# A change to a kernel

A Trainium2 kernel in Tile. Each change is traced through the code before it is run; then its result is given, and at the end why.

## The inputs

From the reference program:

~~~python
D_MODEL = 1024
BATCH = 1
SEQ = 512
DEPTH = 2
HEAD_DIM = 64
BRANCH_WIDTH = D_MODEL // 4
N_HEADS = BRANCH_WIDTH // HEAD_DIM
N_BRANCHES = 5
DIFF_QK_DIM = HEAD_DIM // 2
DIL_PATTERNS = ((128, 1), (512, 4), (2048, 16))
S5_GROUP = 16
S5_GROUPS = BRANCH_WIDTH // S5_GROUP
S5_STATE = 64
S5_DT_MIN = 1e-3
S5_DT_MAX = 1e-1
CMP_BLOCK = 32
CMP_STRIDE = 16
CMP_HIDDEN = 256
SLC_BLOCK = 64
N_SELECT = 16
WINDOW = 512
MEM_LEN = 256
MEM_HEADS = 4
ROPE_THETA = 10000.0
Q_BLOCK = 128
G_BLOCK = 64
RMS_EPS = 1e-6
NEG_INF = -1e30
FORCE_SCORE = 1e9
IN_SIZES = (BRANCH_WIDTH, BRANCH_WIDTH, BRANCH_WIDTH, BRANCH_WIDTH,
            BRANCH_WIDTH, BRANCH_WIDTH, BRANCH_WIDTH, BRANCH_WIDTH,
            BRANCH_WIDTH, BRANCH_WIDTH,
            BRANCH_WIDTH, HEAD_DIM, HEAD_DIM, HEAD_DIM, HEAD_DIM, HEAD_DIM, HEAD_DIM,
            3 * N_HEADS, BRANCH_WIDTH,
            MEM_HEADS * HEAD_DIM, MEM_HEADS * HEAD_DIM)
IN_COLS = sum(IN_SIZES)
~~~

The reference program's inputs, by name, type and shape:

~~~text
x: float32 [1, 512, 1024]
mem: float32 [1, 256, 1024]
norm_g: float32 [2, 1024]
w_in: float32 [2, 1024, 3980]
diff_lambda: float32 [2, 4, 32]
diff_subln_g: float32 [2, 64]
s5_lambda_re: float32 [2, 16, 64]
s5_lambda_im: float32 [2, 16, 64]
s5_log_dt: float32 [2, 16]
s5_b_re: float32 [2, 16, 64, 16]
s5_b_im: float32 [2, 16, 64, 16]
s5_c_re: float32 [2, 16, 16, 64]
s5_c_im: float32 [2, 16, 16, 64]
s5_d: float32 [2, 16, 16]
w_glu: float32 [2, 256, 512]
b_glu: float32 [2, 512]
nsa_pe: float32 [2, 2, 32, 64]
nsa_w1: float32 [2, 2, 2048, 256]
nsa_w2: float32 [2, 2, 256, 64]
mem_norm_g: float32 [2, 1024]
w_mem_kv: float32 [2, 1024, 512]
w_merge: float32 [2, 1024, 5120]
b_merge: float32 [2, 5120]
w_branch: float32 [2, 5, 256, 1024]
w_out: float32 [2, 1024, 1024]
final_g: float32 [1024]
~~~

## The kernel

This version passes the check below. Parts that the changes do not touch are left out, as marked.

~~~python
import math
from contextlib import ExitStack
import numpy as np
import concourse.bass as bass
import concourse.tile as tile
from concourse import mybir
F32 = mybir.dt.float32
F32R = mybir.dt.float32r
AF = mybir.ActivationFunctionType
ALU = mybir.AluOpType
AX = mybir.AxisListType
L = 2
D = 1024
S = 512
KD = D // 128
BW = 256
HD = 64
NH = 4
MEM = 256
EPS = 1e-6
NEG = -1e30
# ... lines 22 to 29 stand in the diff
RG = {'acc': 3, 'sc': 3, 'o': 2}
AL = {'pt': 'sc', 'ms': 'sc'}
CPACE = 800
SPARE = 1
LAT = 100
# ... lines 35 to 38 left out
RANK = {'att': 1, 'cmp': 1, 'rec': 2, 'ch': 3, 'proj': 4, 'trunk': 5, 'mem': 6}
# ... lines 40 to 49 left out
_OFF = dict(zip(_NAMES, np.concatenate([[0], np.cumsum(_SIZES)[:-1]]).tolist()))
_TURN = np.arange(64).reshape(2, 2, 16).transpose(1, 0, 2).reshape(64)
def _unit_columns():
    u = {}
    ar = np.arange
    for n in ("a_q", "a_k", "a_v", "a_z", "b_v", "b_z", "c_u", "c_z", "d_z", "e_q", "e_z"):
        for i in range(2):
            u[f"{n}{i}"] = _OFF[n] + 128 * i + ar(128)
# ... lines 58 to 61 left out
    u["dk1"] = np.concatenate([_OFF["d_kc"] + ar(64), _OFF["d_vc"] + ar(64)])
    u["dv"] = np.concatenate([_OFF["d_vs"] + ar(64), _OFF["d_vw"] + ar(64)])
    return u
_WIN = _unit_columns()
_UIDX = {n: i for i, n in enumerate(_WIN)}
# ... lines 67 to 76 left out
_COLS = {}
_NCOL = 0
def _add_col(name, n):
    global _NCOL
    _COLS[name] = (_NCOL, n)
    _NCOL += n
for _l in range(L):
    _add_col(f"norm_g{_l}", 8)
    _add_col(f"mem_g{_l}", 8)
# ... lines 86 to 92 stand in the diff
_add_col("li", 16)
_add_col("ldt", 16)
_NKEEP = _NCOL
_NCONST = 906
for _l in range(L):
    _add_col(f"dl{_l}", 128)
def _layouts(p):
    f = np.float32
    def kmaj(w):
        k, m = w.shape[0] // 128, w.shape[1]
        return np.ascontiguousarray(w.reshape(k, 128, m).transpose(1, 0, 2).reshape(128, k * m))
# ... lines 104 to 111 stand in the diff
        cols[:, o:o + n] = a
    for l in range(L):
        w_in = p["w_in"][l]
        for n, c in _WIN.items():
# ... lines 116 to 119 left out
        for n in range(5):
            for j in range(2):
                w = p["w_branch"][l, n][:, 512 * j:512 * j + 512].reshape(2, 128, 4, 128).transpose(1, 2, 0, 3)
                wu[l, _UIDX[f"branch{2 * n + j}"]] = w.reshape(128, 1024)
# ... lines 124 to 128 left out
        for kv in range(2):
            w1 = kmaj(p["nsa_w1"][l, kv]).reshape(128, 16, 256)
            for j in range(4):
                wu[l, _UIDX[f"cmp{kv * 4 + j}"]] = w1[:, 4 * j:4 * j + 4].reshape(128, 1024)
            w2 = p["nsa_w2"][l, kv]
            w2u[l, :, 128 * kv:128 * kv + 128] = kmaj(w2 if kv else w2[:, _TURN])
            pe = p["nsa_pe"][l, kv].reshape(16, 128).T
# ... lines 136 to 154 stand in the diff
    put("li", p["s5_lambda_im"].reshape(16, 128).T)
    put("ldt", np.repeat(p["s5_log_dt"].reshape(16, 2), 64, axis=1).T)
    def rope_tables(half):
        inv = (f(10000.0) ** (-np.arange(half, dtype=f) / f(half))).astype(f)
        ang = (np.arange(S, dtype=f)[:, None] * inv[None, :]).astype(f).astype(np.float64)
# ... lines 160 to 167 left out
    dist = 384 + pq - np.arange(S)[None, :]
    causal = np.where(dist >= 0, 0.0, NEG).astype(f)
    mult = ((dist >= 0) & (dist <= 128)) * 1 + ((dist >= 0) & (dist % 4 == 0) & (dist <= 512)) * 1 + ((dist >= 0) & (dist % 16 == 0)) * 1
# ... lines 171 to 173 left out
    consts = np.zeros((128, _NCONST), f)
    consts[:, 0:512] = causal
    consts[:, 512:640] = cm.reshape(128, 128)
# ... lines 177 to 180 left out
    for g in range(2):
        consts[:8, 770 + 4 * g:774 + 4 * g] = (r >> g)[:, None] == np.arange(4)[None, :]
    consts[:8, 778:906] = (r & 1)[:, None] == (np.arange(128) // 64)[None, :]
    return {
# ... lines 185 to 191 stand in the diff
class _Engine:
    def __init__(self, eng, ready, clock, per, fixed):
        self.eng, self.ready, self.clock, self.per, self.fixed = eng, ready, clock or self, per, fixed
        self.now = 0.0
    def __getattr__(self, name):
        def call(out, *args, **kw):
# ... lines 198 to 204 left out
            if self.eng is not None:
                getattr(self.eng, name)(out, *args, **kw)
        return call
    def cost(self, name, n, out, args):
        return self.fixed + n * (165 if ALU.pow in args else self.per * (1.5 if name == "tensor_tensor_scan" else 1))
# ... lines 210 to 215 left out
class _Queue(_Engine):
    moved = 0.0
    def dma_start(self, out, src):
        self.now = max(self.now, self.clock.now, self.ready.get(src.tensor.name, 0.0)) + (480 if out.shape[0] == 128 else 650)
        self.moved = max(self.moved, self.now + 680) + math.prod(out.shape) * 4 / 360
        self.ready[out.tensor.name] = self.moved + 920
        if self.eng is not None:
            self.eng.dma_start(out, src)
class _Later:
    def __init__(self, eng, ops):
        self.eng, self.ops = eng, ops
# ... lines 227 to 231 left out
class _Streams:
    def __init__(self, clock):
        self.clock, self.alive = clock, []
    def start(self, gen, rank):
        s = _Stream(gen, rank)
        at = next((i for i, x in enumerate(self.alive) if x.rank > rank), len(self.alive))
# ... lines 238 to 268 left out
        self.free = [(0.0, i) for i in range(count)]
    def take(self, name, dt=F32):
        yield lambda: self.free
        t, i = self.free.pop(0)
        yield t
        x = self.pool.tile([128, self.width], dt, tag=f"{self.tag}{i}", name=name)
        self.held[x.tensor.name] = i
        return x
    def give(self, x, when=0.0):
        self.free.append((when, self.held.pop(x.tensor.name)))
        self.free.sort()
class _Arena(_Ring):
# ... lines 281 to 283 left out
    def room(self, n, spare=0):
        def cond():
            if len(self.free) - self.asked < n + spare:
                return False
            self.asked += n
            return True
        return cond
# ... lines 291 to 297 left out
def _trace(ctx, tc, A, plan):
# ... lines 299 to 302 left out
    T = _Tensor(None if dry else nc.tensor, ready, None, 0.42, 0)
    V = _Engine(None if dry else nc.vector, ready, T, 1.042, 68)
    AC = _Engine(None if dry else nc.scalar, ready, T, 0.834, 90)
    G = _Engine(None if dry else nc.gpsimd, ready, T, 2.39, 30)
    SY = _Queue(None if dry else nc.sync, ready, T, 0, 450)
    streams = _Streams(T)
    spawn = streams.start
# ... lines 310 to 314 left out
    dr = pool("spill", space=bass.MemoryType.DRAM)
    psum = pool("psum", space=PS)
    uid = [0]
    def nm(s):
        uid[0] += 1
        return f"{s}_{uid[0]}"
    arena = _Arena(work, NSLOT)
# ... lines 322 to 324 left out
    def take(ring, dt=F32):
        return rings[AL.get(ring, ring)].take(nm(ring), dt)
    def give(ring, x, when=0.0):
        r = rings[AL.get(ring, ring)]
        if x.tensor.name not in r.held:
            r = next(y for y in rings.values() if x.tensor.name in y.held)
        r.give(x, when)
    def slot(s, dt=F32):
        arena.asked -= 1
        t, i = arena.free.pop(0)
        x = work.tile([128, 512], dt, tag=f"slot{i}", name=nm(s))
        arena.held[x.tensor.name] = i
        return x
    def slots(n, s, dt=F32R):
        return [slot(s, dt) for _ in range(n)]
    def free(*ts):
        for t in ts:
            if isinstance(t, (list, tuple)):
                free(*t)
            else:
                arena.give(t, T.now)
    def at(*ts):
        return max(at(*t) if isinstance(t, (list, tuple)) else ready.get(t.tensor.name, 0.0) for t in ts)
    def small(w, tag, dt=F32):
        return sm.tile([128, w], dt, tag=tag, name=nm(tag), bufs=8 if w <= 16 else 2)
    R = {}
    def need(*keys):
        return lambda: all(k in R for k in keys)
    def join(*ss):
        return lambda: all(s.done for s in ss)
# ... lines 355 to 358 left out
    ident = cst[:, 640:768]
# ... lines 360 to 363 left out
    def col(name, i=0, n=1):
        o, _ = _COLS[name]
        return cols[:, o + i:o + i + n]
    def split(hi, lo, src, eng=None):
# ... lines 368 to 371 left out
    def weights_in():
        for i, key in enumerate(plan):
            yield need(("memT", 0)) if i >= AHEAD else need(("x", min(i // 2, 2)))
            name, l, u, c, n = key
            raw = yield from take("raw")
            src = A[name][l] if u is None else A[name][l, u]
            SY.dma_start(raw[:, :n], src[:, c:c + n])
            loading.append((key, raw))
    def weights_hi():
        for key in plan:
            yield lambda: loading
            _, raw = loading.pop(0)
# ... lines 384 to 388 left out
    def weights_lo():
        for key in plan:
            yield lambda: copied
            raw, hi, lo = copied.pop(0)
# ... lines 393 to 398 left out
    def part(name, l, u, c, n=512):
        key = (name, l, u, c, n)
        if dry:
            order.append(key)
# ... lines 403 to 405 left out
            G.now += 1250
# ... lines 407 to 409 left out
        yield at(hi, lo)
# ... lines 411 to 414 left out
    def blocks(l, name, use, pace=0, after=None):
        for j in range(2):
            p = yield from part("wu", l, _UIDX[name], 512 * j)
            for i in range(4):
                c = slice(128 * i, 128 * i + 128)
                if after is not None:
# ... lines 421 to 424 left out
                yield T.now + (pace if i == 3 else 0)
    def mm3(out, a, b, start, stop):
        T.matmul(out, a[0], b[0], start=start, stop=False)
        T.matmul(out, a[0], b[1], start=False, stop=False)
# ... lines 429 to 435 stand in the diff
        scratch = slot("s5")
        ops = []
        v, g = _Later(V, ops), _Later(G, ops)
        used = [0]
        def t16(tag):
            used[0] += C16
            return scratch[:, used[0] - C16:used[0]]
        lr, li, ldt = col("lr", 0, 16), col("li", 0, 16), col("ldt", 0, 16)
        eb = t16("e")
        v.memset(eb, math.e)
        dt_ = t16("dt")
# ... lines 447 to 453 stand in the diff
        v.tensor_scalar(kk, th, 2.0 / math.pi, MAGIC, ALU.mult, ALU.add)
        v.tensor_scalar(kk, kk, MAGIC, None, ALU.subtract)
        r = t16("r")
        c1 = 1.5703125
        c2 = 4.83751296997e-4
        c3 = math.pi / 2 - c1 - float(np.float32(c2))
        v.scalar_tensor_tensor(r, kk, -c1, th, ALU.mult, ALU.add)
        v.scalar_tensor_tensor(r, kk, -float(np.float32(c2)), r, ALU.mult, ALU.add)
        v.scalar_tensor_tensor(r, kk, -c3, r, ALU.mult, ALU.add)
        m4 = t16("m4")
        v.tensor_scalar(m4, kk, 0.25, MAGIC, ALU.mult, ALU.add)
        v.tensor_scalar(m4, m4, MAGIC, -4.0, ALU.subtract, ALU.mult)
        v.tensor_add(m4, m4, kk)
        am = t16("am")
        v.tensor_scalar(am, m4, -1.0, None, ALU.mult)
        v.tensor_max(am, am, m4)
        qc, qs = t16("qc"), t16("qs")
        v.tensor_scalar(qc, am, -1.0, 1.0, ALU.mult, ALU.add)
        v.tensor_scalar(qs, am, -1.0, 2.0, ALU.mult, ALU.add)
        v.tensor_mul(qs, qs, m4)
        r2, ps, pc = t16("r2"), t16("ps"), t16("pc")
        v.tensor_mul(r2, r, r)
        v.tensor_scalar(ps, r2, 1.0 / 362880, -1.0 / 5040, ALU.mult, ALU.add)
        for c in (1.0 / 120, -1.0 / 6):
            v.tensor_mul(ps, ps, r2)
            v.tensor_scalar(ps, ps, c, None, ALU.add)
        v.tensor_mul(ps, ps, r2)
        v.tensor_mul(ps, ps, r)
        v.tensor_add(ps, ps, r)
        v.tensor_scalar(pc, r2, -1.0 / 3628800, 1.0 / 40320, ALU.mult, ALU.add)
        for c in (-1.0 / 720, 1.0 / 24, -0.5):
            v.tensor_mul(pc, pc, r2)
# ... lines 486 to 492 stand in the diff
        v.tensor_sub(cs, cs, t)
# ... lines 494 to 503 stand in the diff
        v.reciprocal(den, den)
        zr, zi = s5p["zr"], s5p["zi"]
        v.tensor_mul(zr, nr, lr)
        v.tensor_mul(t, ni, li)
        v.tensor_add(zr, zr, t)
        v.tensor_mul(zr, zr, den)
        v.tensor_mul(zi, ni, lr)
# ... lines 511 to 516 stand in the diff
        free(scratch)
    hb, hg, lam, lamsg = {}, {}, {}, {}
    def bias_params(l):
        hb[l] = cp.tile([128, 40], F32, name=f"hb{l}")
        V.tensor_scalar(hb[l], col(f"b_merge{l}", 0, 40), 0.5, None, ALU.mult)
        hg[l] = cp.tile([128, 4], F32, name=f"hg{l}")
        V.tensor_scalar(hg[l], col(f"b_glu{l}", 0, 4), 0.5, None, ALU.mult)
    def lambda_params(l):
        init = 0.8 - 0.6 * math.exp(-0.3 * l)
        pt = yield from take("tmp")
        pr = pt[:, 0:64].rearrange("p (a b) -> p a b", a=2)
        dlt = pt[:, 128:256]
        o, _ = _COLS[f"dl{l}"]
        SY.dma_start(dlt, A["cols"][:, o:o + 128])
        yield at(pt)
        dl = dlt.rearrange("p (a b c) -> p a b c", a=2, b=2)
        V.tensor_mul(pr, dl[:, :, 0, :], dl[:, :, 1, :])
        sd, eb, ex = (cp.tile([128, 2], F32, name=f"{n}{l}") for n in ("dls", "dle", "dlx"))
        V.tensor_reduce(sd, pr, AX.X, ALU.add)
        give("tmp", pt, V.now)
        V.memset(eb, math.e)
        yield V.now
        G.tensor_tensor(ex, eb, sd, ALU.pow)
        yield G.now
# ... lines 541 to 544 left out
        V.tensor_scalar(lamsg[l], col(f"subln{l}"), 1.0 - init, None, ALU.mult)
        R["lam", l] = True
    def rms_rows(ssp, n, inv, ntok=NT, ring="ms"):
# ... lines 548 to 554 left out
        pt = yield from take("ms")
# ... lines 556 to 595 left out
        AC.activation(gh[k], x, AF.Copy, scale=g)
# ... lines 597 to 599 left out
    def early_products(l):
# ... lines 601 to 603 left out
        for group in groups:
# ... lines 605 to 607 left out
            for j in range(2):
                ps = []
# ... lines 610 to 637 left out
    def make_h(l, ssp, xb):
        rep = yield from rms_rows(ssp, 4, 1.0 / D)
        hh, hl, _, used = R["g", l]
# ... lines 641 to 661 left out
    def mem_kv(l):
# ... lines 663 to 683 left out
        for k in range(KD):
            yield at(raws[k // 2], cols)
            c = slice(256 * (k % 2), 256 * (k % 2) + 256)
            raw, hi, lo, g = raws[k // 2][:, c], mh[k // 2][:, c], ml[k // 2][:, c], col(f"mem_g{l}", k)
# ... lines 688 to 711 left out
        js = []
# ... lines 713 to 724 left out
        for i in range(2):
            a = yield from take("acc")
            yield from blocks(l, f"mem{2 + i}", lambda k, w: mm3(a[:, :MEM], w, mk(k, slice(0, MEM)), k == 0, k == KD - 1))
            def put(pt, i=i):
                v = pt[:, :MEM].rearrange("p (m h d) -> p m h d", m=2, h=2)
                for mt in range(2):
                    yield from split(vv[mt][:, 2 * i:2 * i + 2, 0:64], vv[mt][:, 2 * i:2 * i + 2, 64:128], v[:, mt])
# ... lines 732 to 748 left out
        yield from blocks(l, name, use, after=after if len(made) < KD or not made[-1].done else None)
        return a
    def token_major(a, n, put, scale=None):
# ... lines 752 to 759 left out
        pt = yield from take("acc")
# ... lines 761 to 765 left out
    def values(l, name, i, out):
        a = yield from proj(l, f"{name}{i}")
        def put(pt):
            v = pt.rearrange("p (t h d) -> p t h d", t=NT, h=2)
            for j in range(2):
                vs = out[j].rearrange("p (t h c) -> p t h c", t=2, h=2)
                yield from split(vs[:, :, :, 0:64], vs[:, :, :, 64:128], v[:, 2 * j:2 * j + 2])
# ... lines 773 to 804 left out
    def blocks3(j):
        x = j % 3
        return [slice(32 * y, 32 * y + 32) for y in (x, *(y for y in range(3) if y != x))]
    def stacked3(d, t, j, second=False):
        x, y, z = blocks3(j)
        lo, hi = (y, z) if second else (z, y)
        r = slice(32 * j, 32 * j + 32)
        AC.copy(d[r], t[r])
        yield AC.now
        V.tensor_tensor(d[lo], t[r], d[r].bitcast(F32), ALU.subtract)
        for b in (x, hi):
            if b != r:
                AC.copy(d[b], t[r])
    OFF = (0, 128, 384, 768)
    def causal_exp(qk, mask, scale):
        p = yield from take("prob")
        nb, den = small(4, "nb"), small(4, "den")
# ... lines 822 to 837 left out
    def transposed(srcs):
        pt = yield from take("pt")
# ... lines 840 to 873 left out
    def proj_a(l, i, tabs):
        st, js = {}, []
# ... lines 876 to 903 left out
    def head_a(l, i, hh):
        yield need(("pa", l, i), ("lam", l))
        st, vs = R["pa", l, i]
        vv = [x.rearrange("p (t h c) -> p t h c", t=2, h=2) for x in vs]
        ps, ds = [], []
# ... lines 909 to 918 left out
        for qt in range(NT):
            n = 128 * qt + 128
            s0, s1 = (x[:, OFF[qt]:OFF[qt] + n] for x in ps)
# ... lines 922 to 944 left out
    def proj_b(l, tabs):
        js, q, k, kl, vs = [], [], [], [], [[], []]
# ... lines 947 to 986 left out
    def head_b(l, h):
# ... lines 988 to 993 left out
        p, den = yield from causal_exp(qk_stack(q, h, k[h], kl[pr]), dil, SC64)
# ... lines 995 to 1005 left out
    def proj_dk(l, tabs):
# ... lines 1007 to 1009 left out
        kk, kl = slots(2, "dkk"), slots(2, "dkl")
# ... lines 1011 to 1033 left out
    def proj_d(l, tabs):
        qn, qr, js = [], [], []
        for i in range(2):
# ... lines 1037 to 1041 left out
            def one(i=i, a=a, x=x, t=t, sw=sw, ns=ns):
# ... lines 1043 to 1048 left out
                rs = slots(2, "dqr")
# ... lines 1050 to 1057 left out
        raw = yield from take("rs")
# ... lines 1059 to 1061 left out
        def put(pt):
            v = pt.rearrange("p (t c) -> p t c", t=NT)
            for jj in range(2):
                yield from split(vs[jj][:, :, 0:64], vs[jj][:, :, 64:128], v[:, :, 64 * jj:64 * jj + 64])
# ... lines 1066 to 1071 left out
        hh, hl, _ = R["h", l]
# ... lines 1073 to 1082 left out
        pt = yield from take("acc")
# ... lines 1084 to 1090 left out
        AC.activation(gt, gt, AF.Tanh, scale=0.5)
# ... lines 1092 to 1102 left out
        AC.activation(t, t, AF.Tanh, scale=SQ2PI)
        yield AC.now
        V.scalar_tensor_tensor(dst, t, 1.0, y, ALU.add, ALU.mult)
    def compress(l):
# ... lines 1107 to 1113 left out
        for kv in range(2):
# ... lines 1115 to 1122 left out
            ps = yield from take("ms")
# ... lines 1124 to 1146 left out
            ps = yield from take("ms")
# ... lines 1148 to 1153 left out
            ps = yield from take("ms")
# ... lines 1155 to 1166 left out
            else:
# ... lines 1168 to 1174 left out
                vr = vrt[:, 0:256].rearrange("p (h d) -> p h d", h=4)
# ... lines 1176 to 1183 left out
    def compressed_d(l):
        yield need(("pd", l), ("kv", l))
        xa, kk, kl = R["dk", l]
# ... lines 1187 to 1202 left out
        mx, den = small(16, "cmx"), small(16, "cden")
# ... lines 1204 to 1207 left out
        AC.activation(p, p, AF.Exp, scale=SC64)
# ... lines 1209 to 1218 left out
        pt = yield from take("pt")
# ... lines 1220 to 1222 left out
        ch, cl = slots(2, "ch")
# ... lines 1224 to 1227 left out
    def head_d(l, h):
        yield need(("dc", l))
        ch, cl = R["dc", l]
        xa, kk, kl = R["dk", l]
# ... lines 1232 to 1235 left out
        for j in range(2):
            p, den = yield from causal_exp(qk_stack(qr, h, kk[j], kl[j]), causal, SC64)
# ... lines 1238 to 1252 left out
    def proj_e(l):
        q, js = [], []
# ... lines 1255 to 1269 left out
    def head_e(l, h):
        yield need(("pe", l), ("mem", l))
        q = R["pe", l]
        ks, kls, vm, tiles = R["mem", l]
# ... lines 1274 to 1276 left out
        nb, den = small(4, "nb"), small(4, "den")
        for g in range(2):
            s = yield from take("sc")
            for i in range(2):
                qt = 2 * g + i
                r = slice(64 * hh, 64 * hh + 64)
# ... lines 1283 to 1287 left out
            for i in range(2):
                qt = 2 * g + i
                AC.activation(p3[:, qt, :], s[:, 256 * i:256 * i + 256], AF.Exp, bias=nb[:, qt:qt + 1], scale=SC64,
                              accum_out=den[:, qt:qt + 1])
# ... lines 1292 to 1294 left out
        r = small(8, "rec")
        V.reciprocal(r[:, :4], den)
# ... lines 1297 to 1304 left out
            T.matmul(o, vm[kt][:, h, :], pl, start=False, stop=kt == 1)
            untaken(ph, pl)
        give("prob", p, T.now)
        yield from fold(o, ot, h)
# ... lines 1309 to 1327 stand in the diff
            G.tensor_tensor(x, c0, cb, ALU.mult)
            G.tensor_tensor(y, s0, sb, ALU.mult)
            G.tensor_tensor(c1, x, y, ALU.subtract)
            G.tensor_tensor(x, s0, cb, ALU.mult)
# ... lines 1332 to 1461 stand in the diff
        for yt in ys:
            gg, hi, lo = slot("gg"), slot("gh", F32R), slot("gl", F32R)
            def one(gg=gg, hi=hi, lo=lo, yt=yt):
                t = yield from take("tmp")
                yield from gelu2(gg, yt, t)
                give("tmp", t, V.now)
                yield V.now
                yield from split(hi, lo, gg)
                free(yt, gg)
            gl.append((hi, lo))
            js.append(spawn(one(), 1))
        yield join(*js)
# ... lines 1474 to 1476 left out
        for k in range(2):
            w.append((yield from part("wu", l, _UIDX["glu0"], 512 * k)))
        for i in range(2):
            tt = []
            for j in (i + 2, i):
                a = yield from take("acc")
                c = slice(128 * j, 128 * j + 128)
                for k in range(2):
                    mm3(a, (w[k][0][:, c], w[k][1][:, c]), gl[k], k == 0, k == 1)
                if j >= 2:
# ... lines 1487 to 1493 stand in the diff
            yield AC.now
            V.scalar_tensor_tensor(tt[1], tt[0], 1.0, tt[1], ALU.add, ALU.mult)
            give("tmp", tt[0], V.now)
            out.append(tt[1])
# ... lines 1498 to 1502 left out
    def merge(l, n, z, mixed, first, last):
        bps, js = [], []
        o = R["o", l, n]
        for i in range(2):
            a = yield from proj(l, f"{z}{i}")
            t = yield from take("tmp")
            hi = yield from take("bh", F32R)
            lo = yield from take("bl", F32R)
            def one(a=a, t=t, hi=hi, lo=lo, ot=o[i]):
                AC.activation(t, a, AF.Tanh, scale=0.5)
                yield AC.now
                V.scalar_tensor_tensor(t, t, 1.0, a, ALU.add, ALU.mult)
                give("acc", a, V.now)
# ... lines 1516 to 1519 left out
                give("tmp", t, V.now)
            js.append(spawn(one(), 1))
            bps.append((hi, lo))
# ... lines 1523 to 1565 left out
    def w_out(l, mhl, xres):
        more = l + 1 < L
# ... lines 1568 to 1573 left out
        xos, js = {}, []
# ... lines 1575 to 1591 left out
        def half(m, h, a, sq):
# ... lines 1593 to 1604 left out
        def finish(h, end, *js):
# ... lines 1606 to 1609 left out
            xs = [x[:, 256 * h:256 * h + 256] for x in xb]
# ... lines 1611 to 1632 left out
        if not more:
            yield arena.room(1)
            ends, ps = [end, slot("sq")], {}
# ... lines 1636 to 1658 left out
    def projections():
        for l in range(L):
            yield need(("h", l))
            tabs, which = None, None
            for b in ORDER[l]:
# ... lines 1664 to 1666 left out
                if which != (b == "a"):
# ... lines 1668 to 1671 left out
                    tabs = rope_table(int(which))
                    yield at(tabs)
                if b == "b":
                    yield from proj_b(l, tabs)
                elif b == "d":
                    yield from proj_dk(l, tabs)
                    yield from proj_d(l, tabs)
                else:
                    for i in range(2):
# ... lines 1681 to 1684 left out
                        yield from proj_a(l, i, tabs)
            free(tabs)
    jobs = []
    for l in range(L):
        for b in ORDER[l]:
            if b == "d":
                jobs.append(compressed_d(l))
            jobs += [head_a(l, h // 2, h % 2) if b == "a" else dict(b=head_b, d=head_d, e=head_e)[b](l, h) for h in range(4)]
    def attentions():
        while jobs:
            yield from jobs.pop(0)
    def compression():
        for l in range(L):
            yield need(("dk", l))
            yield from compress(l)
    def recurrences():
        yield need((AFTER["s"], 0))
        yield from s5_params()
        for l in range(L):
# ... lines 1704 to 1715 stand in the diff
        xb = slots(KD, "x", F32)
        R["g", 0] = slots(KD, "hh"), slots(KD, "hl"), set(), set()
        if EARLY[0]:
            spawn(early_products(0), 1)
        for k in range(KD):
            SY.dma_start(xb[k], xin[:, k, :])
# ... lines 1722 to 1724 left out
        SY.dma_start(cst, A["consts"])
        R["x", 2] = R["x"] = True
        tot = yield from take("gate")
        def chunk(k):
            yield at(xb[k], cols)
            yield from scaled_part(0, k, xb[k])
            yield from sumsq(xb[k], tot, k, S, AC, V)
        js = [spawn(chunk(k), 1) for k in range(KD)]
        yield join(*js)
# ... lines 1734 to 1736 left out
        for l in range(L):
            bias_params(l)
    xin = A["xT"].rearrange("p (k t) -> p k t", k=KD)
    def trunk():
        yield need(("h", 0))
        xres = xin
        for l in range(L):
            mixed, mhl = None, []
            for i, b in enumerate(MERGES[l]):
# ... lines 1746 to 1763 left out
    for _ in range(WORKERS):
# ... lines 1765 to 1786 left out
~~~

## The check

Each version is built for the chip and then run in the instruction-level simulator with its race detector on. The run must end, and the outputs must be finite and agree with the reference within bounds. A version can fail by a data race, a semaphore race, a deadlock, NaN or inf, wrong values, a read of memory that it has not written, or a refusal by the build. The simulator fills memory that was never written with NaN and refuses most reads of bytes that still belong to an earlier tile. Tile gives a tile its slot at its first write; tiles of one tag take their slots in the order in which the code first writes them, while other ready work may be reordered; a deadlock over slots is found when the kernel is built. The race detector takes semaphore waits and drains, with what follows from them, as order. Queue order serves between TensorE's matmuls and transposes, except in the row-tile case below; on another engine it does not order a compute instruction's write after an earlier compute instruction's read, whatever the distance. It also counts as data races, when nothing orders them, two engines on one PSUM bank and 32-partition quadrant, reads included; two matmuls from different row tiles of one tiling mode into one bank and quadrant; and two Pool instructions in which different Q7 cores both read or both write the same 16 partitions, the cores being counted from each operand's start partition. A wait on an engine's compute instruction covers its earlier compute instructions. Most reads of SBUF or PSUM bytes last written under another tensor's name are refused, padding included.

## Change 1, to the kernel above

~~~diff
--- before.py
+++ after.py
@@ -22,8 +22,8 @@
 NT = S // 128
 SC64 = 64.0 ** -0.5
 SC32 = 32.0 ** -0.5
-TB = 128
-NB = S // TB
+TC = 8
+NJ = S // TC
 NSLOT = 56
 NPROB = 3
 RING = {'whi': 6, 'raw': 7, 'wlo': 5, 'ph': 2, 'pl': 2, 'rs': 1, 'gate': 3, 'tmp': 4, 'bh': 2, 'bl': 2}
@@ -86,7 +86,7 @@
     _add_col(f"b_merge{_l}", 40)
     _add_col(f"b_glu{_l}", 4)
     _add_col(f"subln{_l}", 1)
-    _add_col(f"s5_d{_l}", 2)
+    _add_col(f"s5_d{_l}", 32)
     _add_col(f"pe{_l}", 32)
 _add_col("final_g", 8)
 _add_col("lr", 16)
@@ -104,8 +104,8 @@
     wu = np.empty((L, NU, 128, 1024), f)
     wdg = np.empty((L, 128, 8 * 12), f)
     w2u = np.empty((L, 128, 256), f)
-    bu = np.zeros((L, 2, 96, 4, 2, 128), f)
-    cu = np.zeros((L, 128, 2, 8, 32), f)
+    bb = np.zeros((L, 128, 2, 8, 32), f)
+    cw = np.zeros((L, 128, 4, 8, 16), f)
     cols = np.zeros((128, _NCOL), f)
     def put(name, a):
         o, n = _COLS[name]
@@ -136,19 +136,21 @@
             o, _ = _COLS[f"pe{l}"]
             for par in range(2):
                 cols[64 * kv:64 * kv + 64, o + 16 * par:o + 16 * par + 16] = pe[64 * par:64 * par + 64]
-        for s in range(8):
-            for gg in range(2):
-                g = 2 * s + gg
-                for ri, (b, c) in enumerate(((p["s5_b_re"], p["s5_c_re"]), (p["s5_b_im"], p["s5_c_im"]))):
-                    for r in range(3):
-                        bu[l, s // 4, 32 * r + 16 * gg:32 * r + 16 * gg + 16, s % 4, ri, 64 * gg:64 * gg + 64] = b[l, g].T
-                    cu[l, 64 * gg:64 * gg + 64, ri, s, 16 * gg:16 * gg + 16] = c[l, g].T
+        for i, n in enumerate(("s5_b_re", "s5_b_im", "s5_c_re", "s5_c_im")):
+            w = p[n][l] if i < 2 else p[n][l].transpose(0, 2, 1)
+            cw[l, :, i] = w.reshape(8, 128, 16).transpose(1, 0, 2)
+            if i < 2:
+                for gg in range(2):
+                    bb[l, 64 * gg:64 * gg + 64, i, :, 16 * gg:16 * gg + 16] = cw[l, 64 * gg:64 * gg + 64, i]
         put(f"norm_g{l}", p["norm_g"][l].reshape(8, 128).T)
         put(f"mem_g{l}", p["mem_norm_g"][l].reshape(8, 128).T)
         put(f"b_merge{l}", p["b_merge"][l].reshape(40, 128).T)
         put(f"b_glu{l}", p["b_glu"][l].reshape(4, 128).T)
         put(f"subln{l}", np.concatenate([p["diff_subln_g"][l]] * 2)[:, None])
-        put(f"s5_d{l}", p["s5_d"][l].reshape(2, 128).T)
+        dd = np.zeros((8, 16, 2, 16), f)
+        for q in range(16):
+            dd[:, q, :, q] = p["s5_d"][l].reshape(2, 8, 16)[:, :, q].T
+        put(f"s5_d{l}", dd.reshape(128, 32))
         put(f"dl{l}", np.broadcast_to(p["diff_lambda"][l].reshape(1, 128), (128, 128)))
     put("final_g", p["final_g"].reshape(8, 128).T)
     put("lr", p["s5_lambda_re"].reshape(16, 128).T)
@@ -185,7 +187,7 @@
         "xT": kmaj(np.ascontiguousarray(p["x"][0].T)),
         "memT": kmaj(np.ascontiguousarray(p["mem"][0].T)),
         "wu": wu, "wdg": wdg, "w2u": w2u,
-        "bu": bu.reshape(L, 2, 96, 1024), "cu": cu.reshape(L, 128, 512),
+        "bb": bb.reshape(L, 128, 512), "cw": cw.reshape(L, 128, 512),
         "cols": cols, "rope": rope.reshape(128, 2048).astype(f),
         "consts": consts, "dil": dil,
     }
@@ -429,7 +431,7 @@
         T.matmul(out, a[1], b[0], start=False, stop=stop)
     C16 = 16
     s5p = {}
-    for n in ("mag", "cs", "sn", "zr", "zi"):
+    for n in ("mag8", "c8", "s8", "zr", "zi", "ar1", "ai1", "ar2", "ai2", "ar4", "ai4"):
         s5p[n] = cp.tile([128, C16], F32, name="s5" + n)
     def s5_params():
         yield arena.room(1)
@@ -447,7 +449,8 @@
         g.tensor_tensor(dt_, eb, ldt, ALU.pow)
         u = t16("u")
         v.tensor_mul(u, lr, dt_)
-        g.tensor_tensor(s5p["mag"], eb, u, ALU.pow)
+        mag = t16("mag")
+        g.tensor_tensor(mag, eb, u, ALU.pow)
         th = t16("th")
         v.tensor_mul(th, li, dt_)
         kk = t16("kk")
@@ -486,7 +489,7 @@
             v.tensor_scalar(pc, pc, c, None, ALU.add)
         v.tensor_mul(pc, pc, r2)
         v.tensor_scalar(pc, pc, 1.0, None, ALU.add)
-        cs, sn = s5p["cs"], s5p["sn"]
+        cs, sn = t16("cs"), t16("sn")
         t = t16("t")
         v.tensor_mul(cs, pc, qc)
         v.tensor_mul(t, ps, qs)
@@ -494,10 +497,10 @@
         v.tensor_mul(sn, ps, qc)
         v.tensor_mul(t, pc, qs)
         v.tensor_add(sn, sn, t)
-        nr, ni, den = t16("nr"), t16("ni"), t16("den")
-        v.tensor_mul(nr, s5p["mag"], cs)
-        v.tensor_scalar(nr, nr, 1.0, None, ALU.subtract)
-        v.tensor_mul(ni, s5p["mag"], sn)
+        nr, ni, den = t16("nr"), s5p["ai1"], t16("den")
+        v.tensor_mul(s5p["ar1"], mag, cs)
+        v.tensor_scalar(nr, s5p["ar1"], 1.0, None, ALU.subtract)
+        v.tensor_mul(ni, mag, sn)
         v.tensor_mul(den, lr, lr)
         v.tensor_mul(t, li, li)
         v.tensor_add(den, den, t)
@@ -511,6 +514,24 @@
         v.tensor_mul(t, nr, li)
         v.tensor_sub(zi, zi, t)
         v.tensor_mul(zi, zi, den)
+        c, s, m = cs, sn, mag
+        for n in (2, 4, 8):
+            c2, s2, m2 = (s5p["c8"], s5p["s8"], s5p["mag8"]) if n == 8 else (t16("c"), t16("s"), t16("m"))
+            v.tensor_mul(c2, c, c)
+            v.tensor_mul(t, s, s)
+            v.tensor_sub(c2, c2, t)
+            v.scalar_tensor_tensor(s2, c, 2.0, s, ALU.mult, ALU.mult)
+            v.tensor_mul(m2, m, m)
+            v.tensor_mul(t, c2, c2)
+            v.tensor_mul(u, s2, s2)
+            v.tensor_add(t, t, u)
+            v.tensor_scalar(t, t, -0.5, 1.5, ALU.mult, ALU.add)
+            v.tensor_mul(c2, c2, t)
+            v.tensor_mul(s2, s2, t)
+            if n < 8:
+                v.tensor_mul(s5p[f"ar{n}"], m2, c2)
+                v.tensor_mul(s5p[f"ai{n}"], m2, s2)
+            c, s, m = c2, s2, m2
         for eng, name, args in ops:
             getattr(eng, name)(*args)
             yield eng.now + 130
@@ -1309,19 +1330,16 @@
         if last_of((l, "e"), 4):
             free(tiles)
             R["o", l, 4] = [outs[l, "e", 0], outs[l, "e", 1]]
-    def s5_tables(l, half, ctt, stt, xyt):
-        ct, st = (x.rearrange("p (s t) -> p s t", s=4) for x in (ctt, stt))
+    def s5_tables(l, ctt, stt, xyt):
+        ct, st = (x.rearrange("p (s t) -> p s t", s=8) for x in (ctt, stt))
         V.memset(ct[:, :, 0:1], 1.0)
         V.memset(st[:, :, 0:1], 0.0)
-        ck, sk = small(4, "ck"), small(4, "sk")
-        o = 8 * l + 4 * half
-        V.tensor_copy(ck, s5p["cs"][:, o:o + 4])
-        V.tensor_copy(sk, s5p["sn"][:, o:o + 4])
+        ck, sk = s5p["c8"][:, 8 * l:8 * l + 8], s5p["s8"][:, 8 * l:8 * l + 8]
         n = 1
-        while n < TB:
-            xy = xyt.rearrange("p (a s t) -> p a s t", a=2, s=4)
+        while n < NJ:
+            xy = xyt.rearrange("p (a s t) -> p a s t", a=2, s=8)
             x, y = xy[:, 0, :, 0:n], xy[:, 1, :, 0:n]
-            cb, sb = ck.unsqueeze(2).to_broadcast([128, 4, n]), sk.unsqueeze(2).to_broadcast([128, 4, n])
+            cb, sb = ck.unsqueeze(2).to_broadcast([128, 8, n]), sk.unsqueeze(2).to_broadcast([128, 8, n])
             c0, s0 = ct[:, :, 0:n], st[:, :, 0:n]
             c1, s1 = ct[:, :, n:2 * n], st[:, :, n:2 * n]
             yield V.now
@@ -1332,130 +1350,180 @@
             G.tensor_tensor(y, c0, sb, ALU.mult)
             G.tensor_tensor(s1, x, y, ALU.add)
             n *= 2
-            a, b, c, s = small(4, "da"), small(4, "db"), small(4, "ck"), small(4, "sk")
-            V.tensor_mul(a, ck, ck)
-            V.tensor_mul(b, sk, sk)
-            V.tensor_sub(c, a, b)
-            V.scalar_tensor_tensor(s, ck, 2.0, sk, ALU.mult, ALU.mult)
-            V.tensor_mul(a, c, c)
-            V.tensor_mul(b, s, s)
-            V.tensor_add(a, a, b)
-            V.tensor_scalar(a, a, -0.5, 1.5, ALU.mult, ALU.add)
-            V.tensor_mul(c, c, a)
-            V.tensor_mul(s, s, a)
-            ck, sk = c, s
-        return ct, st, ck, sk
-    def s5_proj(l, i):
-        yield arena.room(14, SPARE)
+            if n < NJ:
+                a, b, c, s = small(8, "da"), small(8, "db"), small(8, "ck"), small(8, "sk")
+                V.tensor_mul(a, ck, ck)
+                V.tensor_mul(b, sk, sk)
+                V.tensor_sub(c, a, b)
+                V.scalar_tensor_tensor(s, ck, 2.0, sk, ALU.mult, ALU.mult)
+                V.tensor_mul(a, c, c)
+                V.tensor_mul(b, s, s)
+                V.tensor_add(a, a, b)
+                V.tensor_scalar(a, a, -0.5, 1.5, ALU.mult, ALU.add)
+                V.tensor_mul(c, c, a)
+                V.tensor_mul(s, s, a)
+                ck, sk = c, s
+    def s5_powers(l, xs, ys, tmp, conj):
+        for n in (1, 2, 4):
+            t = tmp.rearrange("p (b a n c) -> p b a n c", b=2, a=4, n=4)
+            t1, t2 = t[:, 0, :, 0:n], t[:, 1, :, 0:n]
+            for h in range(2):
+                ar, ai = (s5p[f"{a}{n}"][:, 8 * l + 4 * h:8 * l + 4 * h + 4].unsqueeze(2).unsqueeze(3).to_broadcast([128, 4, n, 16]) for a in ("ar", "ai"))
+                x, y = xs[h], ys[h]
+                x0, y0, x1, y1 = x[:, :, 0:n], y[:, :, 0:n], x[:, :, n:2 * n], y[:, :, n:2 * n]
+                V.tensor_tensor(t1, x0, ar, ALU.mult)
+                V.tensor_tensor(t2, y0, ai, ALU.mult)
+                V.tensor_tensor(x1, t1, t2, ALU.add if conj else ALU.subtract)
+                yield V.now - 300
+                V.tensor_tensor(t1, y0, ar, ALU.mult)
+                V.tensor_tensor(t2, x0, ai, ALU.mult)
+                V.tensor_tensor(y1, t1, t2, ALU.subtract if conj else ALU.add)
+                yield V.now - 300
+    def s5_operators(l):
+        yield arena.room(12, SPARE)
+        cwt, bbt, tmp = slots(3, "c", F32)
+        et, pt = slots(4, "e", F32), slots(4, "p", F32)
+        kkt = slot("kk")
+        SY.dma_start(cwt, A["cw"][l])
+        SY.dma_start(bbt, A["bb"][l])
+        yield at(cwt)
+        br, bi, cr, ci = (cwt[:, 128 * i:128 * i + 128].rearrange("p (s c) -> p s c", s=8) for i in range(4))
+        ev, pv_ = ([x.rearrange("p (a c t) -> p a t c", a=4, t=8) for x in y] for y in (et, pt))
+        er, ei, prr, pri = ev[:2], ev[2:], pv_[:2], pv_[2:]
+        tm = tmp[:, 0:64].rearrange("p (s c) -> p s c", s=4)
+        for h in range(2):
+            q = slice(4 * h, 4 * h + 4)
+            o = slice(8 * l + 4 * h, 8 * l + 4 * h + 4)
+            zr, zi, ar, ai = (s5p[n][:, o].unsqueeze(2).to_broadcast([128, 4, 16]) for n in ("zr", "zi", "ar1", "ai1"))
+            for d, x0, a0, x1, a1, op in ((er[h], cr, zr, ci, zi, ALU.subtract), (ei[h], cr, zi, ci, zr, ALU.add),
+                                          (prr[h], br, ar, bi, ai, ALU.subtract), (pri[h], br, ai, bi, ar, ALU.add)):
+                V.tensor_tensor(d[:, :, 0], x0[:, q], a0, ALU.mult)
+                V.tensor_tensor(tm, x1[:, q], a1, ALU.mult)
+                V.tensor_tensor(d[:, :, 0], d[:, :, 0], tm, op)
+                yield V.now - 300
+            V.tensor_scalar(ei[h][:, :, 0], ei[h][:, :, 0], -1.0, None, ALU.mult)
+        yield from s5_powers(l, er, ei, tmp, True)
+        yield at(et, bbt)
+        kp = yield from take("ms")
+        for s in range(8):
+            o = kp[32 * (s % 4):32 * (s % 4) + 32, 128 * (s // 4):128 * (s // 4) + 128]
+            T.matmul(o, bbt[:, 32 * s:32 * s + 32], er[s // 4][:, s % 4], start=True, stop=False)
+            T.matmul(o, bbt[:, 256 + 32 * s:256 + 32 * s + 32], ei[s // 4][:, s % 4], start=False, stop=True)
+        kk = kkt[:, 0:480].rearrange("p (h c) -> p h c", h=2)
+        kp2 = kp[:, 0:256].rearrange("p (h c) -> p h c", h=2)
+        V.memset(kk[:, :, 0:112], 0.0)
+        AC.copy(kk[:, :, 128:240], kp2[:, :, 16:128])
+        V.tensor_tensor(kk[:, :, 112:128], kp2[:, :, 0:16], col(f"s5_d{l}", 0, 32).rearrange("p (h c) -> p h c", h=2), ALU.add)
+        give("ms", kp, max(AC.now, V.now))
+        yield max(AC.now, V.now)
+        kd = dr.tile([128, 480], F32, name=nm("kd"))
+        SY.dma_start(kd, kkt[:, 0:480])
+        for h in range(2):
+            AC.copy(tmp[0:64], et[h][64:128])
+            yield AC.now
+            AC.copy(et[h][64:128], et[2 + h][0:64])
+            yield AC.now
+            AC.copy(et[2 + h][0:64], tmp[0:64])
+            yield AC.now
+        yield from s5_powers(l, prr, pri, tmp, False)
+        free(cwt, bbt, tmp, kkt)
+        yield arena.room(8)
+        m2 = slots(4, "m2", F32)
+        def place(b):
+            x = yield from take("tmp")
+            for g in range(4):
+                src = bass.AP(kd.tensor, kd.offset + (4 * (b % 2) + g) * 16 * 480 + (b // 2) * 240, [[480, 16], [16, 8], [1, 128]])
+                SY.dma_start(x[:, 128 * g:128 * g + 128], src)
+            yield at(x)
+            AC.copy(m2[b].rearrange("p (g c t) -> p g c t", g=4, t=TC), x.rearrange("p (g t c) -> p g c t", g=4, t=TC))
+            give("tmp", x, AC.now)
+        js = [spawn(place(b), RANK["rec"]) for b in range(4)]
+        m1 = slots(4, "m1", F32)
+        for i in range(4):
+            yield at(pt[i])
+            ps = yield from take("pt")
+            for a in range(4):
+                T.transpose(ps[:, 128 * a:128 * a + 128], pt[i][:, 128 * a:128 * a + 128], ident)
+            AC.copy(m1[i], ps)
+            give("pt", ps, AC.now)
+            free(pt[i])
+            yield T.now
+        yield arena.room(4)
+        ctt, stt, xyt, mgt = slots(4, "cs", F32)
+        mg = mgt.rearrange("p (s t) -> p s t", s=8)
+        V.memset(mg[:, :, 0:1], 0.0)
+        V.tensor_copy(mg[:, :, 1:NJ], s5p["mag8"][:, 8 * l:8 * l + 8].unsqueeze(2).to_broadcast([128, 8, NJ - 1]))
+        yield from s5_tables(l, ctt, stt, xyt)
+        free(xyt)
+        yield join(*js)
+        return et, m1, m2, (ctt, stt, mgt)
+    def s5_in(l, i):
+        yield arena.room(2, SPARE)
         a = yield from proj(l, f"c_u{i}")
-        u, ust, bt = slot("u"), slots(4, "us"), slots(2, "bt")
-        V.tensor_copy(u, a)
-        give("acc", a, V.now)
+        u, uc = slot("u"), slot("uc")
+        AC.copy(u.rearrange("p (s j) -> p s j", s=TC), a.rearrange("p (j s) -> p s j", s=TC)[:, ::-1, :])
+        give("acc", a, AC.now)
+        yield AC.now
+        ud = dr.tile([128, S], F32, name=nm("ud"))
+        SY.dma_start(ud, u)
+        SY.dma_start(uc.rearrange("p (g j) -> p g j", g=8), bass.AP(ud.tensor, ud.offset, [[NJ, 128], [16 * S, 8], [1, NJ]]))
+        free(u)
+        return uc
+    def s5_chunks(l, ucs, et, m1, m2, tabs):
+        ctt, stt, mgt = tabs
+        yield arena.room(6)
+        rr, ri, t1, t2 = slots(4, "r", F32)
+        yield at(ucs, m1, tabs)
+        for x, y, z, ca, cb in ((0, rr, t2, ctt, stt), (1, t1, ri, stt, ctt)):
+            ps = yield from take("ms")
+            for s in range(8):
+                for gg in range(2):
+                    g = 2 * s + gg
+                    w = m1[2 * x + s // 4][:, 128 * (s % 4) + 64 * gg:128 * (s % 4) + 64 * gg + 64]
+                    T.matmul(ps[64 * gg:64 * gg + 64, NJ * s:NJ * s + NJ], w, ucs[g // 8][:, NJ * (g % 8):NJ * (g % 8) + NJ], start=True, stop=True)
+            V.tensor_tensor(y, ps, ca, ALU.mult)
+            V.tensor_tensor(z, ps, cb, ALU.mult)
+            give("ms", ps, V.now)
+            yield T.now
+        free(m1)
         yield V.now
-        js = [spawn(stacked3(ust[j], u, j), 1) for j in range(4)]
-        def b_in(j):
-            raw = yield from take("rs")
-            SY.dma_start(raw[0:96], A["bu"][l, i][:, 512 * j:512 * j + 512])
-            yield at(raw)
-            AC.copy(bt[j][0:96], raw[0:96])
+        V.tensor_tensor(rr, rr, t1, ALU.add)
+        V.tensor_tensor_scan(rr, mgt, rr, 0.0, ALU.mult, ALU.add)
+        V.tensor_tensor(ri, ri, t2, ALU.subtract)
+        V.tensor_tensor_scan(ri, mgt, ri, 0.0, ALU.mult, ALU.add)
+        yield V.now - 300
+        V.tensor_tensor(t1, rr, stt, ALU.mult)
+        V.tensor_tensor(rr, rr, ctt, ALU.mult)
+        V.tensor_tensor(t2, ri, stt, ALU.mult)
+        V.tensor_tensor(ri, ri, ctt, ALU.mult)
+        xs = slots(2, "xs", F32)
+        for x, r in zip(xs, (slice(0, 64), slice(64, 128))):
+            V.tensor_tensor(x[0:64], rr[r], t2[r], ALU.subtract)
+            V.tensor_tensor(x[64:128], ri[r], t1[r], ALU.add)
+        free(tabs, rr, ri, t1, t2)
+        yield V.now
+        yield at(m2)
+        js = []
+        yield arena.room(2)
+        yts = slots(2, "y", F32)
+        def back(i, ps, yt):
+            AC.copy(yt, ps)
+            give("ms", ps, AC.now)
             yield AC.now
-            for e in range(2):
-                r, c = blocks3(2 * j + e)[1], slice(256 * e, 256 * e + 256)
-                G.tensor_tensor(bt[j][r, c], raw[r, c], bt[j][r, c].bitcast(F32), ALU.subtract)
-            give("rs", raw, G.now)
-        js += [spawn(b_in(j), 1) for j in range(2)]
+            yd = dr.tile([128, S], F32, name=nm("yd"))
+            SY.dma_start(bass.AP(yd.tensor, yd.offset, [[NJ, 128], [16 * S, 8], [1, NJ]]), yt.rearrange("p (g j) -> p g j", g=8))
+            SY.dma_start(yt, yd)
+        for i in range(2):
+            ps = yield from take("ms")
+            for g in range(8):
+                c, a, s = NJ * g, 128 * (g // 2), 4 * i + g // 2
+                T.matmul(ps[:, c:c + NJ], m2[2 * i + g // 4][:, 128 * (g % 4):128 * (g % 4) + 128], ucs[i][:, c:c + NJ], start=True, stop=False)
+                T.matmul(ps[:, c + 1:c + NJ], et[i + 2 * (g % 2)][:, a:a + 128], xs[g % 2][:, NJ * s:NJ * s + NJ - 1], start=False, stop=True)
+            js.append(spawn(back(i, ps, yts[i]), 1))
+            yield T.now
+        free(xs, et, m2, ucs)
         yield join(*js)
-        return u, ust, bt
-    def s5_out(l):
-        yield arena.room(3)
-        craw, cz, ctm = slots(3, "c", F32)
-        SY.dma_start(craw, A["cu"][l])
-        yield at(craw)
-        cr, ci = (craw[:, 256 * i:256 * i + 256].rearrange("p (s c) -> p s c", s=8) for i in range(2))
-        czr, czi = (cz[:, 256 * i:256 * i + 256].rearrange("p (s c) -> p s c", s=8) for i in range(2))
-        tm = ctm[:, 0:256].rearrange("p (s c) -> p s c", s=8)
-        zr = s5p["zr"][:, 8 * l:8 * l + 8].unsqueeze(2).to_broadcast([128, 8, 32])
-        zi = s5p["zi"][:, 8 * l:8 * l + 8].unsqueeze(2).to_broadcast([128, 8, 32])
-        V.tensor_mul(czr, cr, zr)
-        V.tensor_mul(tm, ci, zi)
-        V.tensor_sub(czr, czr, tm)
-        yield V.now - 300
-        V.tensor_mul(czi, cr, zi)
-        V.tensor_mul(tm, ci, zr)
-        V.tensor_add(czi, czi, tm)
-        V.tensor_scalar(czi, czi, -1.0, None, ALU.mult)
-        free(craw, ctm)
-        return cz, czr, czi
-    def s5_half(l, half, u, ust, bt, cz):
-        ctt, stt, xyt = slots(3, "cs", F32)
-        ct, st, ce, se = yield from s5_tables(l, half, ctt, stt, xyt)
-        free(xyt)
-        _, czr, czi = cz
-        yield at(ctt, stt, ust, bt)
-        def b2(x):
-            return x.rearrange("p (b t) -> p b t", b=NB)
-        def chains(qs):
-            if qs[0]:
-                yield arena.room(4, SPARE)
-            rr, ri, t1, t2 = slots(4, "r", F32)
-            for q in qs:
-                s = 4 * half + q
-                cb = ct[:, q, :].unsqueeze(1).to_broadcast([128, NB, TB])
-                sb = st[:, q, :].unsqueeze(1).to_broadcast([128, NB, TB])
-                c = 256 * (q % 2)
-                vr = yield from take("ms")
-                T.matmul(vr, bt[q // 2][0:96, c:c + 128], ust[q][0:96, :], start=True, stop=True)
-                V.tensor_tensor(b2(rr), b2(vr), cb, ALU.mult)
-                V.tensor_tensor(b2(t2), b2(vr), sb, ALU.mult)
-                give("ms", vr, V.now)
-                yield V.now - 300
-                vi = yield from take("ms")
-                T.matmul(vi, bt[q // 2][0:96, c + 128:c + 256], ust[q][0:96, :], start=True, stop=True)
-                free(ust[q])
-                V.tensor_tensor(b2(t1), b2(vi), sb, ALU.mult)
-                V.tensor_tensor(b2(ri), b2(vi), cb, ALU.mult)
-                give("ms", vi, V.now)
-                yield V.now
-                G.tensor_tensor(rr, rr, t1, ALU.add)
-                G.tensor_tensor(ri, ri, t2, ALU.subtract)
-                yield G.now - 200
-                mg = s5p["mag"][:, 8 * l + s:8 * l + s + 1].to_broadcast([128, TB])
-                for b in range(NB):
-                    bs = slice(TB * b, TB * b + TB)
-                    if b:
-                        e = TB * b - 1
-                        ini = small(4, "ini")
-                        c1, s1 = ce[:, q:q + 1], se[:, q:q + 1]
-                        V.tensor_scalar(ini[:, 0:1], ri[:, e:e + 1], s1, None, ALU.mult)
-                        V.scalar_tensor_tensor(ini[:, 1:2], rr[:, e:e + 1], c1, ini[:, 0:1], ALU.mult, ALU.subtract)
-                        V.tensor_scalar(ini[:, 2:3], rr[:, e:e + 1], s1, None, ALU.mult)
-                        V.scalar_tensor_tensor(ini[:, 3:4], ri[:, e:e + 1], c1, ini[:, 2:3], ALU.mult, ALU.add)
-                        i0, i1 = ini[:, 1:2], ini[:, 3:4]
-                    else:
-                        i0 = i1 = 0.0
-                    V.tensor_tensor_scan(rr[:, bs], mg, rr[:, bs], i0, ALU.mult, ALU.add)
-                    V.tensor_tensor_scan(ri[:, bs], mg, ri[:, bs], i1, ALU.mult, ALU.add)
-                    yield V.now - 300
-                V.tensor_tensor(b2(t1), b2(rr), cb, ALU.mult)
-                V.tensor_tensor(b2(t2), b2(ri), sb, ALU.mult)
-                yield V.now
-                G.tensor_tensor(t1, t1, t2, ALU.subtract)
-                V.tensor_tensor(b2(rr), b2(rr), sb, ALU.mult)
-                V.tensor_tensor(b2(ri), b2(ri), cb, ALU.mult)
-                yield V.now
-                G.tensor_tensor(ri, rr, ri, ALU.add)
-                yield G.now
-                y = yield from take("ms")
-                r = slice(32 * q, 32 * q + 32)
-                T.matmul(y[r], czr[:, s, :], t1, start=True, stop=False)
-                T.matmul(y[r], czi[:, s, :], ri, start=False, stop=True)
-                V.scalar_tensor_tensor(u[r], u[r], col(f"s5_d{l}", half)[r], y[r], ALU.mult, ALU.add)
-                give("ms", y, V.now)
-                yield V.now - 300
-            free(rr, ri, t1, t2, bt[qs[0] // 2])
-        yield join(*[spawn(chains(qs), RANK["ch"]) for qs in ((0, 1), (2, 3))])
-        free(ctt, stt)
-        return u
+        return yts
     def s5_glu(l, ys):
         yield arena.room(8)
         gl, js = [], []
@@ -1487,7 +1555,8 @@
                     t = yield from take("tmp")
                 else:
                     t = slot("oc")
-                AC.activation(t, a, AF.Tanh if j >= 2 else AF.Identity, bias=hg[l][:, j:j + 1], scale=0.25)
+                AC.activation(t.rearrange("p (j s) -> p s j", s=TC), a.rearrange("p (s j) -> p s j", s=TC), AF.Tanh if j >= 2 else AF.Identity,
+                              bias=hg[l][:, j:j + 1], scale=0.25)
                 give("acc", a, AC.now)
                 tt.append(t)
                 yield 0
@@ -1704,12 +1773,11 @@
             yield from lambda_params(l)
         for l in range(L):
             yield need((AFTER["c"][l], l) if AFTER["c"][l][0] != "o" else ("o", l, "abcde".index(AFTER["c"][l][1])))
-            cz = yield from s5_out(l)
-            ys = []
+            ops = yield from s5_operators(l)
+            ucs = []
             for i in range(2):
-                sp = yield from s5_proj(l, i)
-                ys.append((yield from s5_half(l, i, *sp, cz)))
-            free(cz[0])
+                ucs.append((yield from s5_in(l, i)))
+            ys = yield from s5_chunks(l, ucs, *ops)
             yield from s5_glu(l, ys)
     def opening():
         yield arena.room(3 * KD)
~~~

### Trace

1. The hunks, in order.
- Constants: `TC = 8`, `NJ = 64` replace `TB`, `NB`.
- `s5_d{l}` widens from 2 to 32 columns.
- Host layouts: `bb` [128,2,8,32] and `cw` [128,4,8,16], each 512 wide; `dd` is a diagonal form of `s5_d`.
- `s5p` gains eleven [128,16] tiles; `s5_params` adds squarings in `scratch`.
- `s5_tables` runs on 8 strips of 64.
- New `s5_powers`, `s5_operators` (PSUM `kp`, DRAM `kd`, slots `et`, `pt`, `kkt`, `m1`, `m2`), `s5_in` (DRAM `ud`), `s5_chunks` (DRAM `yd`).
- `s5_glu` permutes its activation; `recurrences` calls the new chain.

2. Does `scratch` overflow? The printed `t16` calls: e, dt, u, mag, th, kk, r, m4, am, qc, qs, r2, ps, pc, cs, sn, t, nr, den make 19; the loop adds 3 for n=2 and 3 for n=4. Total 25 × 16 = 400 ≤ 512. The loop rebinds `c2`, but its use as a range-reduction constant lies earlier. Every `ar/ai{1,2,4}` is written before `s5_powers` reads it.

3. `s5_powers` writes: `tmp` as (b 2, a 4, n 4, c 16) = 512. Trip n=1 writes t=1 from t=0, n=2 writes t=2,3, n=4 writes t=4..7. All eight t of `et`, `pt` are written; the t=0 planes come from the preceding loop. Layout is "(a c t)", viewed as p a t c, so c has step 8.

4. Matmuls into `kp`. s=0: partitions 0:32, columns 0:128; s=3: 96:128; s=4: 0:32, columns 128:256; s=7: 96:128, 128:256. Does the `start=True` at s=4 damage s=0? It clears bits in quadrant 0, but group 0 already ended with `stop=True`, and the data stays. Contraction is 128 rows, one row tile. The moving operand `er[..][:, s%4]` is a [128,8,16] fp32 pattern, giving output column t·16+c. Columns 0:256 are written on all partitions.

5. Evacuation of `kp`, neighbouring lines:
`AC.copy(kk[:, :, 128:240], kp2[:, :, 16:128])` on ScalarE and
`V.tensor_tensor(kk[:, :, 112:128], kp2[:, :, 0:16], col(...), ALU.add)` on VectorE.
Both read one [128,512] fp32 tile, one bank, all four quadrants. The Trainium skill, "PSUM — Partial Sum Buffer", states that two engines on one bank and quadrant collide, reads against reads included, even at disjoint columns. The written ranges in `kkt` are disjoint, so no data edge joins them. What orders them? `kp` is a pool tile, and Tile serializes any pair of two engines on the same bank within one tensor. Both reads name `kp`, so a semaphore stands between them. The suspicion closes on that tracker.

6. A type question on the same lines. `kkt = slot("kk")` takes the default `F32`; `slots(…, F32)` is explicit at every new call. `u`, `uc` are `F32`. No DMA casts, so the Sync queue is legal: `kd`, `ud`, `yd` are all `F32`.

7. Is `kkt[:, 0:480]` whole before the DMA? Per h: 0:112 memset, 112:128, 128:240. 240 × 2 = 480, complete.

8. `place(b)`. Source offset (4(b%2)+g)·16·480 + (b//2)·240, pattern [[480,16],[16,8],[1,128]]. Largest index: b=3, g=3: row 112+15 = 127, column 240+112+127 = 479, in bounds. `kp` rows are 32(s%4)+16gg+cin, so block 4(b%2)+g is the group index mod 8, and half b//2 is s//4. Destination `x[:, 128g:128g+128]` is [128,128]: partition cin·8+j. Source repeats are allowed. The destination's 128 partitions correspond to two source dims 16×8; how the builder pairs them is not printed. The DMA names `kd.tensor`, which the earlier store wrote.

9. Toeplitz check. `uc` partition p = ch·8+s', from `ud` offset p·64 + g·8192 + j; `u` column s'·64+j holds token 8j+7−s'. Row (cin, s') of `m2` reads columns 16s'+16t+c; lag block index s'+t, with lag 0 at block 7 (column 112). Lag = t−(7−s'), which equals output time minus input time; negative lags hit zeros. The reorder into (c,t) matches `et` columns and the `yd` layout ch·8+t.

10. State input. `pt[i]` transposed gives rows (c,t) with B·a^(t+1); row s'=t is input time 7−s'. State at chunk end times a is Σ B a^(8−τ) u, which is a^(s'+1). Then y at t = C z a^t of that state: consistent with `et` t-powers. `w = m1[2x+s//4]` picks re for x=0, im for x=1. Matmul outputs: partitions 0:64 or 64:128, columns 64s; each is a single start/stop, and all 512 columns are filled.

11. Rotation: rr = vr·c + vi·s, ri = vi·c − vr·s; scan with `mg` zero at each strip start; back-rotation xr = rr·c − ri·s, xi = ri·c + rr·s. The code has `rr[r]-t2[r]` and `ri[r]+t1[r]`. `ei` is negated and advanced with `conj`: er' = er·ar + ei·ai, ei' = ei·ar − er·ai, correct for a negated imaginary part.

12. Partition swap. After the three copies, `et[h]` holds er gg0 over ei gg0; `et[2+h]` holds er gg1 over ei gg1. `xs[0]` holds gg0 re over im. For i, g: `et[i+2(g%2)]`, a = 128·(g//2), strip s = 4i+g//2. Matches. The two SBUF inputs of each `xs` op start at the same partition; the 64-partition output starts at 0 or 64. ScalarE copies shift 64 partitions between aligned halves. Tile orders the swap after the `kp` matmuls that read `et`.

13. Final groups. First matmul writes c:c+64 with start; the second adds onto c+1:c+64, 63 columns, bits set by the first, with no start between. The output begins at an odd fp32 column with an odd count. The Trainium skill, "SBUF — State Buffer", asks only for a start at a multiple of the element size, 4 bytes here; the pairing rule concerns 1- and 2-byte transposes. Column c carries `stop=False` only, which has no effect on data. Operands are plain fp32. Each of the 8 groups ends before the next start.

14. `back`: store `yt` to `yd` covers p·64+g·8192+j, every element once; the reload into `yt` follows by RAW on `yd` and WAR on `yt`. Result: channel rows, columns t·64+j; `s5_glu` maps `a` (s j) to `t` (j s). The D term sits at lag 0: `dd[blk, q, h, q]`, correct.

15. Arena accounts: room 12 = 3+4+4+1; room 8 = `m2`+`m1`; 4; 2 per `s5_in`; 6 = 4+2; 2. `free(u)` precedes DMA completion only in the Python ring; the next tile of that tag waits for release. Peak held is about 23 of 56; `_Arena` internals and concurrent demand are left out. `small(8,"ck")` has 8 buffers over 5 trips. SBUF growth is 120+ bytes of columns and six small tiles; the total cannot be formed.

16. Weighing. No printed line yields a certain fault; indices, signs and coverage agree. The riskiest access is the ScalarE and VectorE read of `kp`, closed by Tile's same-bank serialization within one tile. Next stand the hand-built DRAM patterns and the 63-column matmul, then fp32 accuracy of the powers. The forecast is a pass.

Verdict before the run: it passes the check (chance of passing: 62 in 100).

### Result

The version passed the check.

## Why change 1 passed

A near version failed with a data race:

~~~text
PsumBankConflict: PSUM bank conflict (core 0): PE WRITE(ms_1224_5217) and the earlier PE WRITE(ms_1224_5217) both use PSUM bank 2, partitions 0-31, and nothing orders them: the earlier instruction is PE instruction #2139 and engine PE is only synchronized with PE instructions through #2100. PSUM collision: two Tensor Engine matmuls from different row tiles (stationary operands at SBUF partitions 0 and 64, tiling mode 64x128) write the same PSUM bank quadrant (partitions 0-127 and 0-127) without ordering. The PE array runs different row tiles of one tiling mode concurrently; on trn2 this is NRT error 1004 (PSUM_COLLISION) at 4 or more fp32 columns per matmul and silently wrong sums at 1-2 col [cut]
~~~

From that version to this one:

~~~diff
--- before.py
+++ after.py
@@ -1419,4 +1419,11 @@
         kd = dr.tile([128, 480], F32, name=nm("kd"))
         SY.dma_start(kd, kkt[:, 0:480])
+        for h in range(2):
+            AC.copy(tmp[0:64], et[h][64:128])
+            yield AC.now
+            AC.copy(et[h][64:128], et[2 + h][0:64])
+            yield AC.now
+            AC.copy(et[2 + h][0:64], tmp[0:64])
+            yield AC.now
         yield from s5_powers(l, prr, pri, tmp, False)
         free(cwt, bbt, tmp, kkt)
@@ -1465,5 +1472,5 @@
     def s5_chunks(l, ucs, et, m1, m2, tabs):
         ctt, stt, mgt = tabs
-        yield arena.room(4)
+        yield arena.room(6)
         rr, ri, t1, t2 = slots(4, "r", F32)
         yield at(ucs, m1, tabs)
@@ -1490,7 +1497,9 @@
         V.tensor_tensor(t2, ri, stt, ALU.mult)
         V.tensor_tensor(ri, ri, ctt, ALU.mult)
-        V.tensor_tensor(rr, rr, t2, ALU.subtract)
-        V.tensor_tensor(ri, ri, t1, ALU.add)
-        free(tabs, t1, t2)
+        xs = slots(2, "xs", F32)
+        for x, r in zip(xs, (slice(0, 64), slice(64, 128))):
+            V.tensor_tensor(x[0:64], rr[r], t2[r], ALU.subtract)
+            V.tensor_tensor(x[64:128], ri[r], t1[r], ALU.add)
+        free(tabs, rr, ri, t1, t2)
         yield V.now
         yield at(m2)
@@ -1508,11 +1517,10 @@
             ps = yield from take("ms")
             for g in range(8):
-                c, r, s = NJ * g, slice(64 * (g % 2), 64 * (g % 2) + 64), 4 * i + g // 2
+                c, a, s = NJ * g, 128 * (g // 2), 4 * i + g // 2
                 T.matmul(ps[:, c:c + NJ], m2[2 * i + g // 4][:, 128 * (g % 4):128 * (g % 4) + 128], ucs[i][:, c:c + NJ], start=True, stop=False)
-                for e, x in ((et[i], rr), (et[2 + i], ri)):
-                    T.matmul(ps[:, c + 1:c + NJ], e[r, 128 * (s % 4):128 * (s % 4) + 128], x[r, NJ * s:NJ * s + NJ - 1], start=False, stop=x is ri)
+                T.matmul(ps[:, c + 1:c + NJ], et[i + 2 * (g % 2)][:, a:a + 128], xs[g % 2][:, NJ * s:NJ * s + NJ - 1], start=False, stop=True)
             js.append(spawn(back(i, ps, yts[i]), 1))
             yield T.now
-        free(rr, ri, et, m2, ucs)
+        free(xs, et, m2, ucs)
         yield join(*js)
         return yts
~~~

The weak place is the last matmul group in `s5_chunks`, which accumulates into one "ms" tile, one bank. The near version read `e[r, 128 * (s % 4):...]` and `x[r, ...]` with `r = slice(64 * (g % 2), ...)`. These are 64-row matmuls whose stationary operand starts at partition 0 for even g and 64 for odd g, and each writes all 128 partitions of `ps`. The message names this: operands "at SBUF partitions 0 and 64, tiling mode 64x128", tile `ms_1224_5217`, bank 2. The pair is likely trips g and g+1; their columns are disjoint, which does not help.

The rule comes from the message and agrees with the Trainium skill, "PSUM — Partial Sum Buffer": different row tiles may not access one bank at once, and software must synchronize them. TensorE queue order does not.

The passing line is `T.matmul(ps[:, c + 1:c + NJ], et[i + 2 * (g % 2)][:, a:a + 128], xs[g % 2][...])`. It contracts over 128 partitions from 0, like its neighbour on `m2`, so there is one row tile and queue order suffices. The swap of three `AC.copy` lines, run once for each `h`, and the `xs` loop stack real over imaginary parts to allow it. `arena.room(6)` covers 4 + 2 slots. A run on the chip: not run.

The trace in hindsight. Step 1 miscounts: `s5p` does not gain eleven tiles; it now holds eleven where it held five, a net gain of six, as step 15 counts. Step 15's 120 bytes of columns is one layer's 30 columns; the two layers add 240. Neither slip touches the verdict. Steps 12 and 13 carried the pass: they verified the swap, `xs` and the index `et[i + 2 * (g % 2)]`. They checked values and written-bits but never asked what the 128-partition contraction protects; only step 4 tested row tiles, for `kp`. Step 16 therefore ranked the ScalarE and VectorE reads of `kp` above the final group, where the near version broke. Step 8 rested on the unprinted pairing of the 16×8 source dims with 128 partitions, and step 15 on left-out `_Arena` lines. The pass settles, for the simulator, that pairing, the SBUF total, slot demand, the 63-column matmul and the accuracy of the powers.

To carry over. When a change adds matmuls into one PSUM tile, list each stationary operand's start partition and row count, and the tiling mode: 64-row operands at partitions 0 and 64 that write the same bank and quadrant in one tiling mode are not ordered by the TensorE queue, even at disjoint columns. If they are in one tiling mode, check that they contract over one row tile, write separate PSUM tiles, or have a wait or an explicit drain between them.
